# A change to a kernel

A Trainium2 kernel in raw Bass. Each change is traced through the code before it is run; then its result is given, and at the end why.

## The inputs

From the reference program:

~~~python
D_MODEL = 1024
BATCH = 1
SEQ = 1024
DEPTH = 2
DEC_BATCH = 1
DEC_SEQ = 256
PAST_LEN = 128
N_EVEN = (DEPTH + 1) // 2
N_ODD = DEPTH // 2
D_FF = 4 * D_MODEL
EPS = 1e-6
GDN_HEADS = 4
GDN_DK = 128
GDN_DV = 128
GDN_CONV = 5
GDN_CHUNK = 64
GDN_W = GDN_HEADS * GDN_DV
GDN_COLS = 4 * GDN_W + 4 * GDN_HEADS
RWKV_HEADS = 8
RWKV_N = 64
RWKV_W = RWKV_HEADS * RWKV_N
RWKV_DECAY_LORA = 64
RWKV_AAA_LORA = 64
RWKV_GATE_LORA = 128
RWKV_LN_EPS = 64e-5
RWKV_COLS = 3 * RWKV_W + 2 * RWKV_DECAY_LORA + 2 * RWKV_AAA_LORA + RWKV_GATE_LORA
P_EVEN = GDN_COLS + RWKV_COLS
MLA_HEADS = 8
MLA_Q_LORA = 256
MLA_KV_LORA = 128
MLA_NOPE = 128
MLA_ROPE = 64
MLA_V = 128
ROPE_BASE = 10000.0
Q_BLOCK = 128
P_ODD = MLA_Q_LORA + MLA_KV_LORA + MLA_ROPE
kernel_name = 'hybrid_gdn_rwkv7_mla_encoder'
~~~

The reference program's inputs, by name, type and shape:

~~~text
x_prompt: float32 [1, 1024, 1024]
x_sample: float32 [1, 256, 1024]
norm_mix_pre: float32 [2, 1024]
norm_mix_post: float32 [2, 1024]
norm_ffn_pre: float32 [2, 1024]
norm_ffn_post: float32 [2, 1024]
w_ff1: float32 [2, 1024, 4096]
w_ff2: float32 [2, 4096, 1024]
w_in_even: float32 [1, 1024, 3984]
w_out_even: float32 [1, 1024, 1024]
gdn_conv: float32 [1, 5, 1536]
gdn_A_log: float32 [1, 2, 4]
gdn_dt_bias: float32 [1, 2, 4]
gdn_o_norm: float32 [1, 128]
rwkv_mu: float32 [1, 2, 1920]
rwkv_w0: float32 [1, 2, 512]
rwkv_w2: float32 [1, 2, 64, 512]
rwkv_a0: float32 [1, 2, 512]
rwkv_a2: float32 [1, 2, 64, 512]
rwkv_g2: float32 [1, 128, 512]
rwkv_k_k: float32 [1, 512]
rwkv_k_a: float32 [1, 512]
rwkv_r_k: float32 [1, 8, 64]
rwkv_ln_g: float32 [1, 512]
rwkv_ln_b: float32 [1, 512]
w_in_odd: float32 [1, 1024, 448]
mla_q_norm: float32 [1, 256]
mla_w_q_b: float32 [1, 256, 1536]
mla_kv_norm: float32 [1, 128]
mla_w_kv_b: float32 [1, 128, 2048]
w_out_odd: float32 [1, 1024, 1024]
~~~

## The kernel

This version passes the check below. Parts that the changes do not touch are left out, as marked.

~~~python
import math
from contextlib import ExitStack
import numpy as np
import concourse.bass as bass
from concourse import mybir
F32 = mybir.dt.float32
F32R = mybir.dt.float32r
ACT = mybir.ActivationFunctionType
ALU = mybir.AluOpType
AX = mybir.AxisListType
P = 128
D = 1024
KB = D // P
T_PROMPT, T_SAMPLE = 1024, 256
NT = T_PROMPT + T_SAMPLE
TILES = NT // P
TILES_P = T_PROMPT // P
D_FF = 4 * D
EPS = 1e-6
GH, GD = 4, 128
# ... lines 21 to 32 left out
SPAN = T_PROMPT + PAD + T_SAMPLE
PIECES = ((0, 512), (512, 512), (1024, 256))
LEVELS = 7
MH, NOPE, ROPE, MV = 8, 128, 64, 128
Q_LORA, KV_LORA = 256, 128
def bc(ap, n):
    return ap.unsqueeze(2).broadcast_to([ap.shape[0], ap.shape[1], n])
def bcm(ap, m):
    return ap.unsqueeze(1).broadcast_to([ap.shape[0], m, ap.shape[1]])
class Chain:
    def __init__(self, eng, sem, i=None, per=0, before=0):
        self.eng, self.sem, self.i, self.per, self.before, self.n = eng, sem, i, per, before, 0
    def __call__(self, ins):
        self.n += 1
        ins.then_inc(self.sem, 1)
        self.eng.wait_ge(self.sem, self.n if self.i is None else self.i * self.per + (self.before + self.n))
    def done(self):
        assert self.i is None or self.n == self.per, (self.sem, self.n, self.per)
class Env:
    def __init__(self, nc, stack, tag):
        self.nc, self.stack, self.tag, self.made = nc, stack, tag, []
    def sb(self, name, shape, dtype=F32):
        return self.stack.enter_context(self.nc.sbuf_tensor(f"{self.tag}_{name}", shape, dtype))
    def pair(self, name, shape):
        return [self.sb(f"{name}_{part}", shape, F32R) for part in ("high", "low")]
    def banks(self, n):
        return [self.stack.enter_context(self.nc.psum_tensor(f"{self.tag}_bank{i}", [P, 512], F32)) for i in range(n)]
    def sem(self, name):
        sem = self.sems.enter_context(self.nc.semaphore(f"{self.tag}_{name}"))
        self.made.append(sem)
        return sem
# ... lines 64 to 67 left out
    pe.matmul(out, stationary[0], moving[1], start=False, stop=False)
    return pe.matmul(out, stationary[1], moving[0], start=False, stop=stop)
def both(pair, *index):
    return tuple(part[index] for part in pair)
def residual_norm(nc, E, x_src, x_dst, hT, ident, X, g_post, g_pre):
# ... lines 73 to 87 stand in the diff
    def of(views, t):
        return views[0][:, t, :] if t < TILES_P else views[1][:, t - TILES_P, :]
    def col(v, t):
        return v[:, t:t + 1]
    def part(t):
        return slice(None), slice(None), slice(t * P, (t + 1) * P)
    with nc.Block() as block:
        @block.sync
        def _(sp):
# ... lines 97 to 110 stand in the diff
                    if t + AHEAD < TILES:
                        load(t + AHEAD)
                    sp.dma_start(of(x_dst, t), X[:, t, :]).then_inc(stored, 16)
                sp.wait_ge(stored, 16 * TILES)
            else:
                for t in range(1, TILES):
                    if t >= AHEAD:
                        sp.wait_ge(loaded[t % AHEAD], 16 * (t // AHEAD))
                    load(t)
# ... lines 120 to 126 stand in the diff
                if mixed:
# ... lines 128 to 134 stand in the diff
                act.wait_ge(turned, t + 1)
                act.activation(hT[0][part(t)], ps[t % 2][:, :, :], ACT.Copy).then_inc(high_done, 1)
            act.wait_ge(eps_set, 1)
            for t in range(-2, TILES):
                if mixed and t + 2 < TILES:
                    mix_root_of(t + 2)
                if pre and 0 <= t + 1 < TILES:
                    x_root_of(t + 1)
                if pre and t >= 0:
# ... lines 144 to 149 stand in the diff
                    pool.wait_ge(mix_scaled, t + 1)
                    pool.tensor_tensor(X[:, t, :], X[:, t, :], x_old[t % AHEAD][:, :], ALU.add).then_inc(x_updated, 1)
        @block.vector
        def _(dve):
            def mixer(t):
                dve.wait_ge(mix_root, t + 1)
                dve.reciprocal(col(rc1, t), col(rt1, t)).then_inc(mix_inverse, 1)
                dve.wait_ge(mix_inverse, t + 1)
                dve.scalar_tensor_tensor(X[:, t, :], X[:, t, :], col(rc1, t), gpost[:, :], ALU.mult, ALU.mult).then_inc(mix_scaled, 1)
            def rows(t):
                dve.wait_ge(x_root, t + 1)
                dve.reciprocal(col(rc2, t), col(rt2, t)).then_inc(x_inverse, 1)
                dve.wait_ge(x_inverse, t + 1)
                if t >= 2:
                    dve.wait_ge(turned, t - 1)
                dve.scalar_tensor_tensor(h[t % 2][:, :], X[:, t, :], col(rc2, t), gpre[:, :], ALU.mult, ALU.mult).then_inc(h_ready, 1)
            def low(t):
# ... lines 167 to 173 stand in the diff
                if pre and 0 <= t + 1 < TILES:
                    rows(t + 1)
                if pre and t >= 0:
# ... lines 177 to 182 stand in the diff
                    if t >= 2:
                        pe.wait_ge(low_done, t - 1)
                    for k in range(KB):
                        last = pe.transpose(ps[t % 2][:, k, :], h[t % 2][:, k * P:(k + 1) * P], ident[:, :])
                    last.then_inc(turned, 1)
def in_proj_fm(nc, E, hT, w_in, first_col, turns, dst, weights, conv):
# ... lines 189 to 194 left out
    mixed = [E.sb(f"mixed{j}", [P, SPAN]) for j in range(3)]
# ... lines 196 to 200 left out
        E.sem(n) for n in ("w_high", "w_low", "multiplied", "copied", "taps_done", "silu_done", "dve_chain", "zeroed",
                           "taps_loaded", "setup_chain"))
# ... lines 203 to 206 left out
    with nc.Block() as block:
        @block.sync
        def _(sp):
# ... lines 210 to 214 left out
            def store(i, j):
                sp.wait_ge(silu_done if conv else taps_done, 3 * i + j + 1 + (0 if conv else CREDIT))
                blk = dst[bass.ds(i * 3 + j, 1)].rearrange("b p n -> p b n")
                sp.dma_start(blk[:, :, 0:T_PROMPT], mixed[j][:, 0:T_PROMPT].unsqueeze(1)).then_inc(stored[j], 16)
                sp.dma_start(blk[:, :, T_PROMPT:NT], mixed[j][:, T_PROMPT + PAD:SPAN].unsqueeze(1)).then_inc(stored[j], 16)
# ... lines 220 to 231 left out
        def _(pe):
            with pe.Fori(0, turns) as i:
                for j in range(3):
                    pe.wait_ge(w_low, 3 * i + j + 1)
                    for q, (t0, n) in enumerate(PIECES):
                        pe.wait_ge(copied, 9 * i + 3 * j + q + 1)
                        for k in range(KB):
                            last = product(pe, bank[BANK[3 * j + q]][:, 0:n], both(w[j], slice(None), k),
                                           both(hT, slice(None), k, slice(t0, t0 + n)), k == 0, k == KB - 1)
# ... lines 241 to 248 left out
        def silu(act, i, j):
            act.wait_ge(taps_done, 3 * i + j + 1 + CREDIT)
            act.activation(mixed[j][:, :], mixed[j][:, :], ACT.Silu).then_inc(silu_done, 1)
        @block.scalar
        def _(act):
            act.wait_ge(zeroed, 3)
            act.sem_inc(copied, CREDIT)
            def high(i, j):
                act.wait_ge(w_loaded[j], 16 * i + 16)
                act.activation(w[j][0][:, :, :], w_raw[j][:, :, :], ACT.Copy).then_inc(w_high, 1)
            def turn(i, more):
                for j in range(3):
                    act.wait_ge(taps_done, 3 * i + j + 1)
                    for q, (t0, n) in enumerate(PIECES):
                        act.wait_ge(multiplied, 9 * i + 3 * j + q + 1)
                        at = PAD + t0 if q < 2 else PAD + t0 + PAD
                        act.activation(padded[j][:, at:at + n], bank[BANK[3 * j + q]][:, 0:n], ACT.Copy).then_inc(copied, 1)
                    if more:
                        high(i + 1, j)
                    if conv and j > 0:
                        silu(act, i, j - 1)
                if conv:
                    silu(act, i, 2)
            for j in range(3):
                high(0, j)
            with act.Fori(0, turns - 1) as i:
                turn(i, True)
            turn(turns - 1, False)
        @block.vector
        def _(dve):
# ... lines 279 to 290 left out
            with dve.Fori(0, turns) as i:
                link = Chain(dve, dve_chain, i, 3 * (n_taps - 1))
                for j in range(3):
# ... lines 294 to 296 left out
                    out = mixed[j][:, :].unsqueeze(1)
                    for u in range(n_taps):
                        src = padded[j][:, PAD - reach + u:PAD - reach + u + SPAN].unsqueeze(1)
# ... lines 300 to 307 left out
def in_proj_tm(nc, E, hT, w_in, gates, z_dst):
# ... lines 309 to 314 left out
        E.sem(n) for n in ("w_loaded", "w_high", "w_low", "multiplied", "silu_done", "ab_done"))
    stored = [E.sem(f"stored{j}") for j in range(2)]
    with nc.Block() as block:
# ... lines 318 to 326 left out
        def _(pe):
            for t in range(TILES):
# ... lines 329 to 331 left out
                for half, (c0, n) in enumerate(((0, GW), (GW, n_ab))):
                    for k in range(KB):
                        if t + half == 0:
                            pe.wait_ge(w_low, k + 1)
                        last = product(pe, bank[2 * (t % 4) + half][:, 0:n], both(hT, slice(None), k, slice(t * P, (t + 1) * P)),
                                       both(w, slice(None), k, slice(c0, c0 + n)), k == 0, k == KB - 1)
# ... lines 338 to 357 left out
def feed_forward(nc, E, hT, acc, w1, w2):
    GB = 2
    GROUPS = D_FF // (GB * P)
    NQ = len(PIECES)
# ... lines 362 to 370 left out
        E.sem(n) for n in ("w1_loaded", "w2_loaded", "w1_high", "w1_low", "w2_high", "w2_low", "up_product", "relu_done",
                           "squared", "f_high", "f_low", "down_product", "added", "zeroed"))
# ... lines 373 to 377 left out
    with nc.Block() as block:
# ... lines 379 to 411 left out
        def _(act):
# ... lines 413 to 417 left out
            def group(i, more):
                def high(u):
                    q, b = UNITS[u]
                    t0, n = PIECES[q]
                    act.wait_ge(squared, UP * i + u + 1 + 2)
                    act.activation(f[0][:, b, t0:t0 + n], square[u % 2][:, 0:n], ACT.Copy).then_inc(f_high, 1)
# ... lines 424 to 454 left out
        def _(dve):
# ... lines 456 to 460 left out
            with dve.Fori(0, GROUPS) as i:
                def low(u):
                    q, b = UNITS[u]
                    t0, n = PIECES[q]
                    dve.wait_ge(f_high, UP * i + u + 1)
                    dve.tensor_tensor(f[1][:, b, t0:t0 + n], square[u % 2][:, 0:n], f[0][:, b, t0:t0 + n].bitcast(F32),
                                      ALU.subtract).then_inc(f_low, 1)
# ... lines 468 to 481 left out
def prepare_tokens(nc, E, ins, ident, eps, gates, rates, conv_fm, shift_fm, fm_both, fm_dir, tm_both, tm_dir):
# ... lines 483 to 486 left out
    squares = two("squares", [P, 3 * GH, P])
# ... lines 488 to 519 left out
    def blocks(ap):
# ... lines 521 to 525 left out
    with nc.Block() as block:
        @block.sync
        def _(sp):
# ... lines 529 to 534 left out
            def reload_rk(n):
                if n + 2 < TILES:
                    sp.wait_ge(s["from_k"], 4 * n + 4)
                    sp.wait_ge(s["low"], 2 * n + 2)
# ... lines 539 to 545 left out
            sp.dma_start(a_log[:, :], ins["gdn_A_log"].rearrange("n d h -> (n d h)").partition_broadcast(P)).then_inc(s["rate_params"], 16)
            sp.dma_start(dt[:, :], ins["gdn_dt_bias"].rearrange("n d h -> (n d h)").partition_broadcast(P)).then_inc(s["rate_params"], 16)
# ... lines 548 to 590 left out
        def _(pe):
            def turn(n):
                j = n % 2
                pe.wait_ge(qkv_loaded[j], 16 * (n // 2) + 16)
                pe.wait_ge(rk_loaded[j], 16 * (n // 2) + 16)
                if n == 1:
                    pe.wait_ge(s["turned_out"], 2)
                elif n >= 2:
                    pe.wait_ge(s["normal"], 3 * (n - 2) + 3)
                for k in range(GH):
                    pe.transpose(bank[V_BANK[0]][:, k * P:(k + 1) * P], qkv[j][:, 2 * GH + k, :], ident[:, :])
                for k in range(RB):
                    last = pe.transpose(bank[V_BANK[1]][:, k * P:(k + 1) * P], rk[j][:, 2 * RB + k, :], ident[:, :])
                last.then_inc(s["turned"], 1)
# ... lines 605 to 621 left out
            def gate(n):
                pe.wait_ge(s["low"], 2 * n + 2)
# ... lines 624 to 674 left out
        def _(act):
            def squares_qk(n):
# ... lines 677 to 681 left out
                act.activation(squares[j][:, 0:2 * GH, :], qkv[j][:, 0:2 * GH, :], ACT.Square).then_inc(s["squared"], 1)
                act.activation(th[j][:, :], rk[j][:, 12, :], ACT.Tanh).then_inc(s["low"], 1)
                act.wait_ge(s["from_k"], 4 * n + 1)
                act.activation(squares[j][:, 2 * GH:3 * GH, :], kk_raw[j][:, :, :], ACT.Square).then_inc(s["squared"], 1)
# ... lines 686 to 693 left out
            def sigmoids(n):
                j = n % 2
                act.activation(sg[j][:, :], rk[j][:, 14, :], ACT.Sigmoid).then_inc(s["low"], 1)
# ... lines 697 to 833 left out
def mix_scopes(nc, phase, dram, ins, acc, gates, ident, conv_fm, shift_fm, z_tm, stop):
# ... lines 835 to 838 left out
    with ExitStack() as own:
        def sb(name, shape):
            return own.enter_context(nc.sbuf_tensor(name, shape, F32))
# ... lines 842 to 849 left out
def recurrences(nc, E, ins, ident, rates, shift_fm, fm_both, fm_dir, tm_both, tm_dir, out):
    G, GR = 6, 4
# ... lines 852 to 856 left out
    AHEAD = 3
# ... lines 858 to 862 left out
    X = [Xp[quad[g]][:, slot[g], :, :] for g in range(G)]
# ... lines 864 to 943 left out
    def mixed_halves(pair, m, first, h=None):
        n, rows = 1 << m, pair[:, :, :, :]
        at, blocks = (0, GR * P // (2 * n)) if h is None else (h * P, P // (2 * n))
# ... lines 947 to 961 left out
    with nc.Block() as block:
        @block.sync
        def _(sp):
# ... lines 965 to 976 left out
            def load_dir(d, i, o):
                t = tile(d, i, o)
                sp.dma_start(td[d][:, :].unsqueeze(1), tm_dir[d][bass.ds(t, 1)].rearrange("o p n -> p o n")).then_inc(dir_in[d], 16)
# ... lines 980 to 1008 left out
        def _(pe):
# ... lines 1010 to 1054 left out
            def turn(i, n, d, src):
                if n > 0:
                    pe.wait_ge(s["turned_out"], 4 * i + n)
                for k in range(RB):
                    last = pe.transpose(ps[:, 0, k * P:(k + 1) * P], src[d][:, k, :], ident[:, :])
                last.then_inc(s["turned"], 1)
# ... lines 1061 to 1285 left out
        def _(act):
# ... lines 1287 to 1315 left out
            def turned(i, n, d, part):
                act.wait_ge(s["turned"], 4 * i + n + 1)
                act.activation(BK[d][:, part, :], ps[:, 0, :], ACT.Copy).then_inc(s["turned_out"], 1)
# ... lines 1319 to 1480 left out
        def _(dve):
# ... lines 1482 to 1575 left out
            def one_turn(i, more):
# ... lines 1577 to 1590 left out
                for d in range(2):
                    flat = S_r[d][:, :, :, :].rearrange("p k a n -> p k (a n)")
                    scaled = dve.tensor_tensor(flat, flat, bc(e_neg[d][:, :, start_col[d]], P), ALU.mult)
# ... lines 1594 to 1649 left out
def gate_and_project(nc, E, ins, ident, mix, z_tm, tm_both, w_out):
# ... lines 1651 to 1665 left out
    params, eps_set, centred, squared, summed, rooted, inverse, dve_chain, act_chain, pool_chain, used_g, used_r = (
        E.sem(n) for n in ("params", "eps_set", "centred", "squared", "summed", "rooted", "inverse", "dve_chain",
                           "act_chain", "pool_chain", "used_g", "used_r"))
    w_high, w_low_dve, w_low_pool, turned, high_done, low_done, multiplied, done = (
        E.sem(n) for n in ("w_high", "w_low_dve", "w_low_pool", "turned", "high_done", "low_done", "multiplied", "done"))
# ... lines 1671 to 1678 left out
    with nc.Block() as block:
        @block.sync
        def _(sp):
            def load(t):
                j = t % 2
                sp.dma_start(z[j][:, :], z_tm[t]).then_inc(loaded[j], 16)
                sp.dma_start(gb[j][:, :, :].rearrange("p a n -> p (a n)"), tm_both[t][:, 3 * GW:5 * GW]).then_inc(loaded[j], 16)
            sp.dma_start(o_norm[:, :], ins["gdn_o_norm"][0].partition_broadcast(P)).then_inc(params, 16)
            sp.dma_start(ln_g[:, :], ins["rwkv_ln_g"][0].partition_broadcast(P)).then_inc(params, 16)
            sp.dma_start(ln_b[:, :], ins["rwkv_ln_b"][0].partition_broadcast(P)).then_inc(params, 16)
# ... lines 1689 to 1698 left out
        def _(pe):
            def turn(t):
                pe.wait_ge(used_r, t + 1)
                pe.wait_ge(used_g, t + 1)
                if t >= 2:
                    pe.wait_ge(low_done, t - 1)
                for k in range(KB):
                    last = pe.transpose(ps[t % 2][:, k // 4, (k % 4) * P:(k % 4 + 1) * P], mix[:, t, k * P:(k + 1) * P], ident[:, :])
                last.then_inc(turned, 1)
            turn(0)
            for t in range(TILES):
                if t + 1 < TILES:
                    turn(t + 1)
                pe.wait_ge(low_done, t + 1)
# ... lines 1713 to 1725 left out
        def _(act):
            def square(t):
# ... lines 1728 to 1730 left out
                act.activation(sq[t % 2][:, :], mix[:, t, :], ACT.Square).then_inc(squared, 1)
# ... lines 1732 to 1737 left out
            def high(t):
                act.wait_ge(turned, t + 1)
                if t >= 2:
                    act.wait_ge(multiplied, t - 1)
                act.activation(halves(mT[t % 2][0]), ps[t % 2][:, :, :], ACT.Copy).then_inc(high_done, 1)
# ... lines 1743 to 1745 left out
            act.wait_ge(eps_set, 2)
# ... lines 1747 to 1782 left out
        def _(dve):
# ... lines 1784 to 1808 left out
            def low(t):
                dve.wait_ge(high_done, t + 1)
                dve.tensor_tensor(halves(mT[t % 2][1]), ps[t % 2][:, :, :], halves(mT[t % 2][0]).bitcast(F32),
                                  ALU.subtract).then_inc(low_done, 1)
            dve.memset(eps_g[:, :], EPS).then_inc(eps_set, 1)
            dve.memset(eps_r[:, :], LN_EPS).then_inc(eps_set, 1)
# ... lines 1815 to 1833 left out
def latents(nc, E, ins, hT, spare, ql, kvl, kvlT, krA, krB, tables, row_scale, raw_weights):
    n_cols = Q_LORA + KV_LORA + ROPE
    half = ROPE // 2
# ... lines 1837 to 1853 left out
    (ones_loaded, tables_loaded, gains_loaded, weights_loaded, eps_set, w_high, w_low, swap_high, swap_low, multiplied,
     squared, q_high, q_low, raw_out, sums, rooted, row_rooted, row_inverse, row_done, inverse, normal, kv_high, kv_low,
     terms, turned, kr_high, kr_done, zeroed) = (
        E.sem(n) for n in ("ones_loaded", "tables_loaded", "gains_loaded", "weights_loaded", "eps_set", "w_high", "w_low",
# ... lines 1858 to 1860 left out
    NQ = len(PIECES)
# ... lines 1862 to 1869 left out
    with nc.Block() as block:
# ... lines 1871 to 1885 left out
        def _(pe):
            def blocks(q):
# ... lines 1888 to 1918 left out
        def _(act):
            def take(q, b):
# ... lines 1921 to 1924 left out
                act.activation(sq[:, b, 0:n], place(q, b), ACT.Square).then_inc(squared, 1)
# ... lines 1926 to 1937 left out
            def high(q):
                act.wait_ge(normal, q + 1)
                act.activation(kvl[0][:, piece(q)], kvlT[:, piece(q)], ACT.Copy).then_inc(kv_high, 1)
            act.wait_ge(eps_set, 1)
# ... lines 1942 to 1959 left out
            act.wait_ge(kv_high, NQ)
# ... lines 1961 to 1965 left out
        def _(dve):
# ... lines 1967 to 1998 left out
            def low(q):
                dve.wait_ge(kv_high, q + 1)
                dve.tensor_tensor(kvl[1][:, piece(q)], kvlT[:, piece(q)], kvl[0][:, piece(q)].bitcast(F32),
                                  ALU.subtract).then_inc(kv_low, 1)
            dve.memset(eps[:, :], EPS).then_inc(eps_set, 1)
# ... lines 2004 to 2017 left out
            for q in range(1, NQ):
# ... lines 2019 to 2021 left out
                low(q - 1)
                rope(q)
            normalize(NQ - 1)
            low(NQ - 1)
            dve.wait_ge(kr_done, NQ)
            dve.wait_ge(row_done, NQ)
            dve.wait_ge(kv_low, NQ)
def load_head_weights(sp, ins, raw_weights, head, sem):
    half = ROPE // 2
# ... lines 2031 to 2040 left out
def attend(nc, E, ins, ident, ql, kvl, kvlT, krA, krB, tables, row_scale, raw_weights, out):
    NQ = len(PIECES)
    ORDER = (0, 1, 2, 3, 8, 9, 4, 5, 6, 7)
    ALL = MH * TILES
    GROUP = 2
    GROUPS = ALL // GROUP
# ... lines 2047 to 2054 left out
    LAG = 3
    w_sm = [E.sb(f"w_sm{j}", [P, T_PROMPT]) for j in range(LAG + 1)]
    wT = [E.pair(f"wT{j}", [P, TILES_P, GROUP * P]) for j in range(2)]
    mx, neg, total, inv = (E.sb(n, [P, ALL]) for n in ("mx", "neg", "total", "inv"))
    ps = E.stack.enter_context(nc.psum_tensor(f"{E.tag}_ps", [P, 8, 512], F32))
    SCORES, TURN, OUT, SIDE = (0, 2), 4, 6, 7
    loaded = [E.sem(f"loaded{j}") for j in range(2)]
    (rows_turned, rows_high, rows_low, w_flipped, w_flipped_out, wa_product, wa_high, wa_low, wrope_high, wrope_low,
     qa_product, qa_high, qa_low, qr_product, qr_terms, qr_turned, qr_high, qr_low) = (
        E.sem(n) for n in ("rows_turned", "rows_high", "rows_low", "w_flipped", "w_flipped_out", "wa_product", "wa_high",
                           "wa_low", "wrope_high", "wrope_low", "qa_product", "qa_high", "qa_low", "qr_product", "qr_terms",
                           "qr_turned", "qr_high", "qr_low"))
    scored, largest, shifted, exped, inverse, scaled, turned, high_done, low_done, weighted, written = (
        E.sem(n) for n in ("scored", "largest", "shifted", "exped", "inverse", "scaled", "turned", "high_done", "low_done",
                           "weighted", "written"))
# ... lines 2070 to 2081 left out
    def turned_keys(n):
        nk = keys(n)[1]
        return ps[:, TURN:TURN + 2, :].rearrange("p a n -> p (a n)")[:, 0:nk].rearrange("p (b n) -> p b n", n=P)
    def weights(n, part):
        at = n % GROUP
        return wT[(n // GROUP) % 2][part][:, 0:keys(n)[1] // P, at * P:(at + 1) * P]
    def row_tiles(i):
        return slice(4 * i, min(4 * i + 4, TILES))
# ... lines 2090 to 2092 left out
    with nc.Block() as block:
# ... lines 2094 to 2100 left out
        def _(pe):
            def flip(g):
                j = g % 2
                if g >= 2:
                    pe.wait_ge(loaded[j], LOADED * (g // 2))
                    pe.wait_ge(qr_terms, 2 * NQ * g)
# ... lines 2107 to 2118 left out
            def project(g, q):
                if g == 0:
                    if q == 2:
                        pe.wait_ge(qr_terms, 2)
                elif q == 1:
                    pe.wait_ge(qa_low, NQ * g + 1)
                elif q == 2:
                    pe.wait_ge(qr_terms, 2 * NQ * g + 4)
# ... lines 2127 to 2129 left out
                for k in range(2):
                    last = product(pe, ps[:, side(g, "qa", q), 0:n], both(wa, slice(None), k),
                                   both(ql, slice(None), k, slice(t0, t0 + n)), k == 0, k == 1)
                last.then_inc(qa_product, 1)
            def project_rope(g, q):
# ... lines 2135 to 2139 left out
                elif q == 1:
                    pe.wait_ge(qr_terms, 2 * NQ * g + 2)
                else:
                    pe.wait_ge(qa_low, NQ * g + (2 if q == 0 else 3))
                t0, n = PIECES[q]
                for k in range(2):
                    last = product(pe, ps[:, side(g, "qr", q), 0:n], both(wrope, slice(None), k),
                                   both(ql, slice(None), k, slice(t0, t0 + n)), k == 0, k == 1)
                last.then_inc(qr_product, 1)
            def scores(n):
                h, t = n // TILES, tile(n)
                k0, nk = keys(n)
                queries = slice(t * P, (t + 1) * P)
                if t in (0, 4, 8):
                    pe.wait_ge(qa_low, NQ * h + t // 4 + 1)
                    pe.wait_ge(qr_low, NQ * h + t // 4 + 1)
                if n == 0:
                    pe.wait_ge(rows_low, 2)
                elif n == 1:
                    pe.wait_ge(qr_terms, 4)
# ... lines 2160 to 2162 left out
                for c in range(0, nk, 512):
                    width = min(512, nk - c)
                    o = ps[:, SCORES[n % 2] + c // 512, 0:width]
                    source = slice(k0 + c, k0 + c + width)
                    product(pe, o, both(qa[h % 2], slice(None), queries), both(kvl, slice(None), source), True, False)
# ... lines 2168 to 2170 left out
            def turn(n):
                pe.wait_ge(scaled, n + 1)
                if n >= 1:
                    pe.wait_ge(low_done, n)
                else:
                    pe.wait_ge(qa_low, NQ)
                to = turned_keys(n)
# ... lines 2178 to 2194 stand in the diff
                    last = pe.transpose(row_part(i)[:, t - r.start, :], kvlT[:, t * P:(t + 1) * P], ident[:, :])
                last.then_inc(rows_turned, 1)
            flip(0)
            absorb(0)
            for q in range(2):
                project_rope(0, q)
# ... lines 2201 to 2206 stand in the diff
                        project_rope(0, 2)
                        project(0, 2)
                    if g < MH:
                        if at == 0:
                            flip(g)
                        elif at == 1:
                            absorb(g)
                        elif at in (2, 3, 6):
# ... lines 2215 to 2224 stand in the diff
                if g >= 2:
                    act.wait_ge(loaded[g % 2], LOADED * (g // 2))
                if g > 0:
                    act.wait_ge(qr_product, NQ * g)
# ... lines 2229 to 2237 left out
            def queries(g, q):
                t0, n = PIECES[q]
                act.wait_ge(qa_product, NQ * g + q + 1)
# ... lines 2241 to 2243 left out
            def rope_queries(g, q):
                t0, n = PIECES[q]
                act.wait_ge(qr_turned, NQ * g + q + 1)
# ... lines 2247 to 2249 left out
            def exps(n):
                act.wait_ge(shifted, n + 1)
                if n > LAG:
                    act.wait_ge(turned, n - LAG)
                act.activation(w_sm[n % (LAG + 1)][:, 0:keys(n)[1]], score_row(n), ACT.Exp, bias=neg[:, n:n + 1],
                               scale=row_scale[:, tile(n):tile(n) + 1], accum_out=total[:, n:n + 1]).then_inc(exped, 1)
            def high(n):
                i = n // GROUP
                act.wait_ge(turned, n + 1)
                if i >= 2:
                    act.wait_ge(weighted, i - 1)
                act.activation(weights(n, 0), turned_keys(n), ACT.Copy).then_inc(high_done, 1)
            def write(i):
                h, t = GROUP * i // TILES, tile(GROUP * i)
                act.wait_ge(weighted, i + 1)
                act.activation(out[:, t:t + GROUP, h * P:(h + 1) * P],
                               ps[:, OUT, 0:GROUP * P].rearrange("p (a n) -> p a n", n=P), ACT.Copy).then_inc(written, 1)
# ... lines 2267 to 2270 left out
            flipped(0)
            absorbed(0)
            queries(0, 0)
            rope_queries(0, 0)
# ... lines 2275 to 2280 stand in the diff
                    if n == 1:
                        rope_queries(0, 1)
                        queries(0, 2)
                    if n == 2:
                        rope_queries(0, 2)
                    if g < MH:
# ... lines 2287 to 2289 left out
                        elif at == 1:
                            absorbed(g)
                        if at in (5, 6, 8):
                            rope_queries(g, (5, 6, 8).index(at))
# ... lines 2294 to 2301 stand in the diff
            def turn_queries(g, q):
                n = PIECES[q][1]
                pool.wait_ge(qr_terms, 2 * NQ * g + 2 * q + 2)
                if g + q > 0:
                    pool.wait_ge(qr_low, NQ * g + q)
                pool.tensor_tensor(rot[:, 0:n], term[0][:, 0:n], term[1][:, 0:n], ALU.add).then_inc(qr_turned, 1)
            def scale(n):
                nk = keys(n)[1]
                pool.wait_ge(inverse, n + 1)
                pool.tensor_tensor(w_sm[n % (LAG + 1)][:, 0:nk], w_sm[n % (LAG + 1)][:, 0:nk], inv[:, n:n + 1].broadcast_to([P, nk]),
# ... lines 2312 to 2314 left out
            for n in range(ALL):
# ... lines 2316 to 2322 left out
        def _(dve):
# ... lines 2324 to 2331 left out
            def queries(g, q):
                t0, n = PIECES[q]
                dve.wait_ge(qa_high, NQ * g + q + 1)
                dve.tensor_tensor(qa[g % 2][1][:, t0:t0 + n], ps[:, side(g, "qa", q), 0:n],
                                  qa[g % 2][0][:, t0:t0 + n].bitcast(F32), ALU.subtract).then_inc(qa_low, 1)
            def rope_terms(g, q):
                t0, n = PIECES[q]
                dve.wait_ge(qr_product, NQ * g + q + 1)
                if g + q > 0:
                    dve.wait_ge(qr_turned, NQ * g + q)
                for u in range(2):
                    at = slice(u * ROPE, (u + 1) * ROPE)
                    dve.tensor_tensor(term[u][:, 0:n], ps[at, side(g, "qr", q), 0:n], tables[at, t0:t0 + n],
                                      ALU.mult).then_inc(qr_terms, 1)
            def rope_queries(g, q):
                t0, n = PIECES[q]
                dve.wait_ge(qr_high, NQ * g + q + 1)
                dve.tensor_tensor(qr[g % 2][ROPE:P, t0:t0 + n], rot[:, 0:n], qr[g % 2][0:ROPE, t0:t0 + n].bitcast(F32),
                                  ALU.subtract).then_inc(qr_low, 1)
            def shift(n):
                dve.wait_ge(scored, n + 1)
                dve.reduce_max(mx[:, n:n + 1], score_row(n), AX.X).then_inc(largest, 1)
# ... lines 2354 to 2359 left out
            def low(n):
                dve.wait_ge(high_done, n + 1)
                dve.tensor_tensor(weights(n, 1), turned_keys(n), weights(n, 0).bitcast(F32), ALU.subtract).then_inc(low_done, 1)
# ... lines 2363 to 2365 left out
                                  ALU.subtract).then_inc(rows_low, 1)
            split_rope_weights(0)
            absorbed(0)
            rope_terms(0, 0)
            queries(0, 0)
# ... lines 2371 to 2376 stand in the diff
                        rope_terms(0, n + 1)
                        queries(0, n + 1)
                    if g < MH:
                        if at == 0:
                            split_rope_weights(g)
# ... lines 2382 to 2384 left out
                            queries(g, (2, 3, 6).index(at))
                        if at in (5, 6, 8):
                            rope_queries(g, (5, 6, 8).index(at))
                        if at in (4, 5, 7):
                            rope_terms(g, (4, 5, 7).index(at))
# ... lines 2390 to 2397 stand in the diff
        return [stack.enter_context(nc.sbuf_tensor(f"{name}_{part}", shape, F32R)) for part in ("high", "low")]
    def one(name, shape, dtype=F32):
        return stack.enter_context(nc.sbuf_tensor(name, shape, dtype))
    raw_weights = [[one(f"{name}{j}", shape) for j in range(2)]
                   for name, shape in (("wq", [P, 2, NOPE]), ("wk", [P, NOPE]), ("wr", [P, 2, 2, ROPE]))]
# ... lines 2403 to 2405 left out
def project_latent(nc, E, ins, ident, mix, w_out):
    CHUNKS = 4
    PER = KB // CHUNKS
    w_raw = E.sb("w_raw", [P, KB, D])
    w = E.pair("w", [P, KB, D])
    wv, wvT = E.sb("wv", [P, MH, MV]), E.sb("wvT", [P, MH, KV_LORA])
    mT = [E.pair(f"mT{j}", [P, D]) for j in range(2)]
    ps = [E.stack.enter_context(nc.psum_tensor(f"{E.tag}_ps{j}", [P, 2, 512], F32)) for j in range(4)]
    w_loaded = [E.sem(f"w_loaded{c}") for c in range(CHUNKS)]
    wv_loaded, flipped, flipped_out, w_product, w_high, w_low, high_done, low_done, multiplied, done = (
        E.sem(n) for n in ("wv_loaded", "flipped", "flipped_out", "w_product", "w_high", "w_low", "high_done", "low_done",
# ... lines 2417 to 2419 left out
    with nc.Block() as block:
# ... lines 2421 to 2428 left out
        def _(pe):
# ... lines 2430 to 2445 left out
            for t in range(TILES):
                pe.wait_ge(low_done, t + 1)
                if t >= 2:
                    pe.wait_ge(done, t - 1)
                for half in range(2):
                    for h in range(MH):
                        if t + half == 0:
                            pe.wait_ge(w_low, h + 1)
                        last = product(pe, ps[2 + t % 2][:, half, :], both(mT[t % 2], slice(None), slice(h * P, (h + 1) * P)),
                                       both(w, slice(None), h, slice(half * 512, (half + 1) * 512)), h == 0, h == MH - 1)
                last.then_inc(multiplied, 1)
        @block.scalar
        def _(act):
            def high(t):
                if t >= 2:
                    act.wait_ge(multiplied, t - 1)
                act.activation(mT[t % 2][0][:, :], mix[:, t, :], ACT.Copy).then_inc(high_done, 1)
            high(0)
            high(1)
# ... lines 2465 to 2470 left out
            for t in range(TILES):
                act.wait_ge(multiplied, t + 1)
                act.activation(two(mix[:, t, :]), ps[2 + t % 2][:, :, :], ACT.Copy).then_inc(done, 1)
                if t + 2 < TILES:
                    high(t + 2)
            act.wait_ge(done, TILES)
        @block.vector
        def _(dve):
            def low(t):
                dve.wait_ge(high_done, t + 1)
                dve.tensor_tensor(mT[t % 2][1][:, :], mix[:, t, :], mT[t % 2][0][:, :].bitcast(F32), ALU.subtract).then_inc(low_done, 1)
            low(0)
            low(1)
# ... lines 2484 to 2486 left out
            for t in range(2, TILES):
                low(t)
            dve.wait_ge(low_done, TILES)
# ... lines 2490 to 2495 left out
def program(nc, ins, outs, stop=99):
# ... lines 2497 to 2500 left out
    with ExitStack() as whole:
        def scope(tag):
            stack = ExitStack()
            E = Env(nc, stack, tag)
            E.sems = whole
            return stack, E
        _, top = scope("top")
        top.stack = whole
        acc = top.sb("acc", [P, TILES, D])
# ... lines 2510 to 2520 left out
        def phase(tag, f, *args, **kw):
            stack, E = scope(tag)
            with stack:
                E.sems = stack
# ... lines 2525 to 2527 left out
        x_tm = dram("x", [TILES, P, D]).rearrange("t p d -> p t d")
        x_mid = (x_tm[:, 0:TILES_P, :], x_tm[:, TILES_P:TILES, :])
        x_out = token_tiles(*outs)
        def pair(stack, name):
            return [stack.enter_context(nc.sbuf_tensor(f"{name}_{part}", [P, KB, NT], F32R)) for part in ("high", "low")]
# ... lines 2533 to 2593 left out
    at = np.concatenate([np.arange(T_PROMPT), np.arange(T_SAMPLE)]).astype(np.float32)
# ... lines 2595 to 2612 left out
~~~

## The check

Each version is built for the chip and then run in the instruction-level simulator with its race detector on. The run must end, and the outputs must be finite and agree with the reference within bounds. A version can fail by a data race, a semaphore race, a deadlock, NaN or inf, wrong values, a read of memory that it has not written, or a refusal by the build. The simulator fills memory that was never written with NaN and refuses most reads of bytes that still belong to an earlier tile.

## Change 1, to the kernel above

~~~diff
--- before.py
+++ after.py
@@ -73,15 +73,18 @@
     mixed, pre = g_post is not None, g_pre is not None
     AHEAD = 3
     x_old = [E.sb(f"x_old{j}", [P, D]) for j in range(AHEAD)]
-    gpost, gpre = E.sb("gpost", [P, D]), E.sb("gpre", [P, D])
+    gain_in = [g for g in (g_post, g_pre) if g is not None]
+    gain_row, one_row = E.sb("gain_row", [1, len(gain_in), D]), E.sb("one_row", [1, P])
+    gain_ps = [E.stack.enter_context(nc.psum_tensor(f"{E.tag}_gain{i}", [P, D], F32)) for i in range(len(gain_in))]
+    gpost, gpre = gain_ps[0], gain_ps[-1]
     eps = E.sb("eps", [P, 1])
     h = [E.sb(f"h{j}", [P, D]) for j in range(2)]
-    squares = [E.sb(f"squares{u}", [P, D]) for u in range(2)]
+    squares = E.sb("squares", [P, D])
     sq1, rt1, rc1, sq2, rt2, rc2 = (E.sb(n, [P, TILES]) for n in ("sq1", "rt1", "rc1", "sq2", "rt2", "rc2"))
     ps = [E.stack.enter_context(nc.psum_tensor(f"{E.tag}_ps{j}", [P, KB, P], F32)) for j in range(2)]
-    (gains, eps_set, mix_squares, mix_root, mix_inverse, mix_scaled, x_updated, x_squares, x_root, x_inverse, h_ready,
+    (row_loaded, one_set, gains, eps_set, mix_squares, mix_root, mix_inverse, mix_scaled, x_updated, x_squares, x_root, x_inverse, h_ready,
      turned, high_done, low_done) = (
-        E.sem(n) for n in ("gains", "eps_set", "mix_squares", "mix_root", "mix_inverse", "mix_scaled", "x_updated",
+        E.sem(n) for n in ("row_loaded", "one_set", "gains", "eps_set", "mix_squares", "mix_root", "mix_inverse", "mix_scaled", "x_updated",
                            "x_squares", "x_root", "x_inverse", "h_ready", "turned", "high_done", "low_done"))
     loaded = [E.sem(f"loaded{j}") for j in range(AHEAD)]
     stored = E.sem("stored")
@@ -97,14 +100,12 @@
             def load(t):
                 dst = x_old[t % AHEAD][:, :] if mixed else X[:, t, :]
                 sp.dma_start(dst, of(x_src, t)).then_inc(loaded[t % AHEAD], 16)
+            load(0)
+            for i, g in enumerate(gain_in):
+                sp.dma_start(gain_row[:, i, :], g.unsqueeze(0)).then_inc(row_loaded, 16)
             if mixed:
-                sp.dma_start(gpost[:, :], g_post.partition_broadcast(P)).then_inc(gains, 16)
-                for t in range(AHEAD):
+                for t in range(1, AHEAD):
                     load(t)
-            if pre:
-                if not mixed:
-                    load(0)
-                sp.dma_start(gpre[:, :], g_pre.partition_broadcast(P)).then_inc(gains, 16)
             if mixed:
                 for t in range(TILES):
                     sp.wait_ge(x_updated, t + 1)
@@ -120,7 +121,7 @@
         @block.scalar
         def _(act):
             def mix_root_of(t):
-                act.activation(squares[0][:, :], X[:, t, :], ACT.Square, accum_out=col(sq1, t)).then_inc(mix_squares, 1)
+                act.activation(squares[:, :], X[:, t, :], ACT.Square, accum_out=col(sq1, t)).then_inc(mix_squares, 1)
                 act.wait_ge(mix_squares, t + 1)
                 act.activation(col(rt1, t), col(sq1, t), ACT.Sqrt, bias=eps[:, :], scale=1.0 / D).then_inc(mix_root, 1)
             def x_root_of(t):
@@ -128,7 +129,7 @@
                     act.wait_ge(x_updated, t + 1)
                 else:
                     act.wait_ge(loaded[t % AHEAD], 16 * (t // AHEAD) + 16)
-                act.activation(squares[1][:, :], X[:, t, :], ACT.Square, accum_out=col(sq2, t)).then_inc(x_squares, 1)
+                act.activation(squares[:, :], X[:, t, :], ACT.Square, accum_out=col(sq2, t)).then_inc(x_squares, 1)
                 act.wait_ge(x_squares, t + 1)
                 act.activation(col(rt2, t), col(sq2, t), ACT.Sqrt, bias=eps[:, :], scale=1.0 / D).then_inc(x_root, 1)
             def high(t):
@@ -144,6 +145,7 @@
                     high(t)
         @block.gpsimd
         def _(pool):
+            pool.memset(one_row[:, :], 1.0).then_inc(one_set, 1)
             if mixed:
                 for t in range(TILES):
                     pool.wait_ge(loaded[t % AHEAD], 16 * (t // AHEAD) + 16)
@@ -167,7 +169,7 @@
                 dve.wait_ge(high_done, t + 1)
                 dve.tensor_tensor(hT[1][part(t)], ps[t % 2][:, :, :], hT[0][part(t)].bitcast(F32), ALU.subtract).then_inc(low_done, 1)
             dve.memset(eps[:, :], EPS).then_inc(eps_set, 1)
-            dve.wait_ge(gains, 16 * (mixed + pre))
+            dve.wait_ge(gains, len(gain_in))
             for t in range(-2, TILES):
                 if mixed and t + 2 < TILES:
                     mixer(t + 2)
@@ -177,6 +179,13 @@
                     low(t)
         @block.tensor
         def _(pe):
+            pe.wait_ge(one_set, 1)
+            pe.wait_ge(row_loaded, 16 * len(gain_in))
+            for i in range(len(gain_in)):
+                for half in range(2):
+                    at = slice(half * 512, (half + 1) * 512)
+                    last = pe.matmul(gain_ps[i][:, at], one_row[:, :], gain_row[:, i, at], start=True, stop=True)
+                last.then_inc(gains, 1)
             if pre:
                 for t in range(TILES):
                     pe.wait_ge(h_ready, t + 1)
@@ -2178,17 +2187,20 @@
                 for b in range(keys(n)[1] // P):
                     last = pe.transpose(to[:, b, :], w_sm[n % (LAG + 1)][:, b * P:(b + 1) * P], ident[:, :])
                 last.then_inc(turned, 1)
-            def weigh(i):
+            def weigh(i, part):
                 k0, nk = keys(GROUP * i)
-                pe.wait_ge(low_done, GROUP * i + GROUP)
-                if i >= 1:
-                    pe.wait_ge(written, i)
-                else:
-                    pe.wait_ge(qr_terms, 2 * NQ)
-                for b in range(nk // P):
+                blocks = nk // P
+                if part == 0:
+                    pe.wait_ge(low_done, GROUP * i + GROUP)
+                    if i >= 1:
+                        pe.wait_ge(written, i)
+                    else:
+                        pe.wait_ge(qr_terms, 2 * NQ)
+                for b in range(part * blocks // 2, (part + 1) * blocks // 2):
                     last = product(pe, ps[:, OUT, 0:GROUP * P], both(kv_rows, slice(None), k0 // P + b),
-                                   both(wT[i % 2], slice(None), b), b == 0, b == nk // P - 1)
-                last.then_inc(weighted, 1)
+                                   both(wT[i % 2], slice(None), b), b == 0, b == blocks - 1)
+                if part == 1:
+                    last.then_inc(weighted, 1)
             for i in range(3):
                 r = row_tiles(i)
                 for t in range(r.start, r.stop):
@@ -2201,6 +2213,8 @@
                 project(0, q)
             for n in range(ALL + LAG + 1):
                 g, at = n // TILES + 1, n % TILES
+                if LAG <= n < ALL + LAG:
+                    turn(n - LAG)
                 if n < ALL:
                     scores(n)
                     if n == 0:
@@ -2215,10 +2229,8 @@
                             project(g, (2, 3, 6).index(at))
                         elif at in (4, 5, 7):
                             project_rope(g, (4, 5, 7).index(at))
-                if n >= LAG + GROUP and n % GROUP == 1:
-                    weigh((n - LAG - GROUP) // GROUP)
-                if LAG <= n < ALL + LAG:
-                    turn(n - LAG)
+                if n > LAG:
+                    weigh((n - LAG - 1) // GROUP, (n - LAG - 1) % GROUP)
         @block.scalar
         def _(act):
             def split_rope_weights(g):
@@ -2275,6 +2287,8 @@
             queries(0, 1)
             for n in range(ALL + LAG + 2):
                 g, at = n // TILES + 1, n % TILES
+                if LAG <= n < ALL + LAG:
+                    high(n - LAG)
                 if n >= LAG + GROUP + 1 and n % GROUP == 0:
                     write((n - LAG - GROUP - 1) // GROUP)
                 if n < ALL:
@@ -2294,8 +2308,6 @@
                         if at in (2, 3, 6):
                             queries(g, (2, 3, 6).index(at))
                     exps(n)
-                if LAG <= n < ALL + LAG:
-                    high(n - LAG)
             act.wait_ge(written, GROUPS)
         @block.gpsimd
         def _(pool):
@@ -2371,6 +2383,8 @@
             rope_queries(0, 0)
             for n in range(ALL + LAG):
                 g, at = n // TILES + 1, n % TILES
+                if n >= LAG:
+                    low(n - LAG)
                 if n < ALL:
                     shift(n)
                     if n < 2:
@@ -2390,8 +2404,6 @@
                     invert(n)
                     if n < 2:
                         rope_queries(0, n + 1)
-                if n >= LAG:
-                    low(n - LAG)
             dve.wait_ge(low_done, ALL)
 def latent_tensors(nc, stack, spare):
     def pair(name, shape):
~~~

### Trace

1. The hunks in order.
 - `residual_norm` tensors: SBUF `gpost`/`gpre` become `gain_row` [1, G, 1024], `one_row` [1, 128] and `gain_ps` in PSUM; two `squares` become one; semaphores `row_loaded` and `one_set` are new.
 - SP: `load(0)`, then the gain rows, then the remaining loads.
 - ACT: both Square outputs go to `squares`.
 - Pool: memset of `one_row`.
 - DVE: waits `gains >= len(gain_in)`.
 - PE: broadcast matmuls into `gain_ps`.
 - `attend`: `weigh(i, part)` is split over two steps; `turn`, `high` and `low` move to the head of their step.

2. PSUM space in `residual_norm`. Each `gain_ps` is 1024*4 = 4096 bytes, two banks; each `ps` is 8*128*4 = 4096 bytes, two banks. With two gains that is 4 + 4 = 8 banks, exactly full. Could another PSUM tensor be live? `attend` takes `[P, 8, 512]`, all eight banks, on its own stack, and phases open their own `ExitStack`, so the printed lines show none. In SBUF, `gain_row` is at most 8 KiB where 8 KiB went, `one_row` adds 512 bytes, and one `squares` gives back 4 KiB. Usage shrinks.

3. Which gain is which? With both, `gain_in = [g_post, g_pre]`, so `gpost = gain_ps[0]` and `gpre = gain_ps[-1] = gain_ps[1]`. With one only, both names are the same tensor, and only the enabled user reads it. The mapping is right.

4. Are the bytes written before the read? `gain_row[:, i, :]` is filled by DMAs that each add 16; PE waits `16 * len(gain_in)`, the full total, so a shared semaphore's partial counts cannot pass it. `one_row` is waited on by `one_set >= 1`. Each matmul writes one 512-column half, one bank, with `start=True`; K is 1, so the result is 1.0*g on all 128 partitions. Both operands are F32 in SBUF, with the same one starting partition. `last.then_inc(gains, 1)` fires per gain; the Trainium skill states that matmuls complete in program order, so the second half covers the first. DVE waits for 1 or 2.

5. Operand legality. `scalar_tensor_tensor(X[:, t, :], X[:, t, :], col(rc1, t), gpost[:, :], ...)` now has one tensor input in PSUM and one in SBUF; the PSUM page of the Trainium skill allows one PSUM tensor input for VectorE. Output is SBUF. Pool, which cannot touch PSUM, reads only `X`, `x_old` and writes `X` and `one_row`. Bank collision: after `gains`, PE writes only `ps`, in other banks than `gain_ps`. The gain reads on DVE therefore meet no other engine.

6. The shared `squares`. Trip t = 0 on ACT: `mix_root_of(2)` writes it, then `act.wait_ge(mix_squares, 3)`; `x_root_of(1)` writes it, then `act.wait_ge(x_squares, 2)`. Each write is waited for before ACT issues the next one. Nothing reads the buffer, so the merging adds no unordered pair.

7. SP loads. Mixed: tiles 0, 1, 2, then the store loop as before. Not mixed: `load(0)`, then the unchanged `range(1, TILES)` branch. Each tile is loaded once, so `loaded` counts match.

8. `weigh` coverage. ALL = 80, LAG = 3, PE runs n = 0..83. n = 4 gives (0,0), n = 5 gives (0,1), n = 82 gives (39,0), n = 83 gives (39,1): 40 groups, `weighted` ends at 40. A prompt group of 8 blocks splits 4/4. `keys` is unseen; a 256-key sample group would split 1/1. `b == 0` starts and `b == blocks - 1` stops, so each block is taken once.

9. The accumulation stays open across steps. Between parts, PE issues `turn` (banks 4, 5), `scores` (0 to 3) and the side products. Could a side product start a group in OUT, bank 6? `side` for g >= 1 is left out. The visible waits of `project` and `flip` name only `qa_low`, `qr_terms` and `loaded`, none about `written`, which points to SIDE, bank 7. Only an unseen mapping could say otherwise.

10. Does part 0 at n = 2i+4 form a cycle? Take i = 0, n = 4. PE: `turn(1)` waits `scaled >= 2` and `low_done >= 1`; `low(0)` headed DVE step 3. Then `scores(4)`, the side work, and `weigh(0, 0)` waiting `low_done >= 2` and `qr_terms >= 6`. ACT step 4 opens with `high(1)`, needing `turned >= 2`, already issued; DVE step 4 opens with `low(1)`. `qr_terms` 6 comes from `rope_terms(0, 2)` in DVE step 1. No loop.

11. A middle trip, i = 10, n = 24. `weigh(10, 0)` waits `low_done >= 22` and `written >= 10`. ACT step 24: `high(21)`, fed by PE's `turn(21)` at the head of the step, then `write((24 - 6)//2 = 9)`, which makes `written` 10 and needs `weighted >= 10`, from `weigh(9, 1)` at PE step 23. `high(21)` needs `weighted >= 9`, from step 21. The ACT and DVE heads depend only on PE's head of the step and on earlier steps, while PE step 23's weigh is a part 1, which has no wait of its own. It clears.

12. Moving `turn(n-3)` before `scores(n)`: it waits `scaled >= n-2`, from Pool's `scale(n-3)`, which needs `inverse` of the softmax row n-3, called as `invert` in DVE step n-3. Nothing there needs `scores(n)`. `exps(n)` waits `turned >= n-3`, which is PE step n-1. `turn(0)` at n = 3 keeps its own `qa_low >= NQ`, supplied in DVE step 1. Pool's loop is partly left out, but its printed waits point backwards.

13. Buffer reuse. `wT[i % 2]` is read through step 2i+5; `high(2i+4)` at step 2i+7 waits `weighted >= i+1`, after part 1. TURN banks: `turn(m)` waits `low_done >= m`, and `low` follows `high_done`. OUT: part 0 overwrites only after `written >= i`. Tail: DVE's n = 82 gives `low(79)`; ACT's n = 84 gives `write(39)`, so `written` reaches 40.

14. Weighing it: no fault follows from the printed lines. The riskiest new access is DVE reading `gpost`/`gpre` from PSUM, closed by `dve.wait_ge(gains, len(gain_in))` after the ordered matmuls; next is the OUT group left open over a step, guarded by `pe.wait_ge(written, i)`. The residual doubts are the unseen `side` mapping and the full eight banks. The forecast is that the check is passed.

Verdict before the run: it passes the check (chance of passing: 88 in 100).

### Result

The version passed the check. It also gave the right result on a Trainium2 chip.

## Why change 1 passed

A near version deadlocked:

~~~text
DeadlockException: Deadlock detected!
simulate(): machine quiescent with 5 timeline(s) still parked — deadlock:
  The program has branches, so an instruction said to be still to come may never run.
  Core 0: PE is stuck at I-13328 (EventSemaphore, just before kernel.py:67): attend_low_done (Sem224) is 80 and must be >= 82. Everything found on this core that adds to it has run; DVE I-15190 (TensorTensor, kernel.py:2374) is the last in program order.
[cut]
~~~

From that version to this one:

~~~diff
--- before.py
+++ after.py
@@ -2212,5 +2212,5 @@
                 project_rope(0, q)
                 project(0, q)
-            for n in range(ALL + LAG + GROUP):
+            for n in range(ALL + LAG + 1):
                 g, at = n // TILES + 1, n % TILES
                 if LAG <= n < ALL + LAG:
~~~

The riskiest place is the end of PE's loop in `attend`. The new call `if n > LAG:` with `weigh((n - LAG - 1) // GROUP, (n - LAG - 1) % GROUP)` has no upper bound of its own, so only `for n in range(ALL + LAG + 1):` ends it. With ALL = 80, LAG = 3 and GROUP = 2 the last trip is n = 83, which gives `weigh(39, 1)`, the second half of the fortieth and last group.

The near version runs `range(ALL + LAG + GROUP)`, one trip more. At n = 84 the call is `weigh(40, 0)`, whose wait is `pe.wait_ge(low_done, GROUP * i + GROUP)`, or 82. DVE's loop ends at n = 82 with `low(79)`, so `low_done` stops at 80. The message gives just these values: PE parked on `attend_low_done` at 80, needing 82, with every found increment run. The rule comes from the code: a wait may not ask for more increments than its producers make.

The old guard, `n >= LAG + GROUP and n % GROUP == 1`, would have skipped the even trip 84; the change removes that guard.

Inside the loop the halves hold because part 0 takes the `low_done` and `written` waits and only part 1 increments `weighted`. The gains in PSUM are covered by `dve.wait_ge(gains, len(gain_in))`.

The trace in hindsight. The forecast was right. Step 8 decided it, by counting PE's trips to n = 83 and `weighted` to 40; step 13 adds that `low(79)` is DVE's last and `write(39)` ACT's last. It did not remark that the new guard leaves the loop bound as the only stop.

Step 9 guessed at `side`, which is left out, step 2 at the absence of other live PSUM tensors, and step 12 at Pool's partly hidden loop. The pass and the right chip result settle these doubts for this version's outcome, though they print no bank mapping.

To carry over. When a step in a software-pipelined loop changes from every second trip to every trip, evaluate its index and its wait target on the last trip against the producer's final count, since the old parity guard may have made an extra trip harmless.
